# A change to a kernel

A Trainium2 kernel in raw Bass. Each change is traced through the code before it is run; then its result is given, and at the end why.

## The inputs

From the reference program:

~~~python
D_MODEL = 1024
BATCH = 1
SEQ = 512
DEPTH = 1
DEC_BATCH = 8
DEC_SEQ = 1
PAST_LEN = 2048
PAGE_SIZE = 128
HEAD_DIM = D_MODEL // 16
NSA_HEADS = 8
NSA_KV_HEADS = 2
NSA_GROUP = NSA_HEADS // NSA_KV_HEADS
MLSTM_HEADS = 4
POOL_GROUPS = 4
NSA_W = NSA_HEADS * HEAD_DIM
KV_W = NSA_KV_HEADS * HEAD_DIM
MLSTM_W = MLSTM_HEADS * HEAD_DIM
POOL_W = POOL_GROUPS * HEAD_DIM
MIX_W = NSA_W + MLSTM_W + POOL_W
IN_SPLITS = (NSA_W, 6 * KV_W, 3 * NSA_HEADS, 3 * MLSTM_W, 2 * MLSTM_HEADS, MLSTM_W, POOL_W)
IN_W = NSA_W + 6 * KV_W + 3 * NSA_HEADS + 3 * MLSTM_W + 2 * MLSTM_HEADS + MLSTM_W + POOL_W
CMP_STRIDE = 16
CMP_LEN = 2 * CMP_STRIDE
SLC_BLOCK = 64
SLC_RATIO = SLC_BLOCK // CMP_STRIDE
N_SEL = 16
WINDOW = 512
Q_BLOCK = 128
MLSTM_CHUNK = 64
POOL_WINDOWS = (2, 4, 8, 16)
POOL_STATE = 15
D_FF = 2816
FFN_CONV = 3
RMS_EPS = 1e-6
NEG = -1e30
FORCE = 1e6
kernel_name = 'hybrid_nsa_mlstm_pool_decoder_step'
~~~

The reference program's inputs, by name, type and shape:

~~~text
x_prompt: float32 [1, 512, 1024]
x_sample: float32 [8, 1, 1024]
cache_k: float32 [1, 160, 128, 2, 2, 64]
cache_v: float32 [1, 160, 128, 2, 2, 64]
cache_win_k: float32 [1, 8, 512, 2, 64]
cache_win_v: float32 [1, 8, 512, 2, 64]
state_mlstm_C: float32 [1, 8, 4, 64, 64]
state_mlstm_n: float32 [1, 8, 4, 64]
state_mlstm_m: float32 [1, 8, 4]
state_pool: float32 [1, 8, 15, 256]
state_ffn_conv: float32 [1, 8, 2, 5632]
page_table: int32 [8, 16]
c_prompt: float32 [1, 1024]
c_sample: float32 [8, 1024]
norm1_g: float32 [1, 1024]
norm2_g: float32 [1, 1024]
ada_w: float32 [1, 1024, 6144]
ada_b: float32 [1, 6144]
w_in: float32 [1, 1024, 2592]
nsa_cmp_pos: float32 [1, 2, 32, 64]
nsa_cmp_w: float32 [1, 2, 64, 64]
nsa_cmp_b: float32 [1, 2, 64]
mlstm_gate_b: float32 [1, 8]
pool_w: float32 [1, 4, 64, 64]
pool_scale: float32 [1, 256]
w_out: float32 [1, 1024, 1024]
ffn_w_up: float32 [1, 1024, 5632]
ffn_conv_w: float32 [1, 3, 5632]
ffn_conv_b: float32 [1, 5632]
ffn_w_down: float32 [1, 2816, 1024]
final_g: float32 [1024]
~~~

## The kernel

This version passes the check below. Parts that the changes do not touch are left out, as marked.

~~~python
from contextlib import ExitStack
import numpy as np
import concourse.bass as bass
from concourse import mybir
F32 = mybir.dt.float32
F32R = mybir.dt.float32r
I32 = mybir.dt.int32
ALU = mybir.AluOpType
ACT = mybir.ActivationFunctionType
AX = mybir.AxisListType.X
P = 128
D = 1024
KD = D // P
S = 512
NB = 8
T = S + NB
ST = S // P
HD = 64
G = 4
NH = 8
PAGE = 128
NPG = 16
NPHYS = 160
HALF = NPG // 2
NCB = 127
NCP = S // 16 - 1
NSB = 33
NSEL = 16
NCAND = NSB - 3
FF = 2816
FC = FF // P
SCALE = HD ** -0.5
NEG = -1e30
EPS = 1e-6
(T_Q, T_KC, T_VC, T_KS, T_KW, T_MK, T_MQ, T_MO, T_PU, T_G, T_VS, T_VW, T_MV) = (0, 4, 5, 6, 7, 8, 10, 12, 14, 16, 17, 18, 19)
# ... lines 36 to 38 left out
N_FM = 17
TH = T // 2
# ... lines 41 to 46 left out
    at, out = 0, {}
# ... lines 48 to 51 left out
PAR, NPAR = _layout([("g1", 8), ("ada_b", 48), ("c", 72), ("cw", 256), ("g2", 8), ("gf", 8), ("conv_w", 132), ("conv_b", 44),
# ... lines 53 to 56 left out
CON, NCON = _layout([("ident", 128), ("ones", 128), ("mean", 128), ("cq", 128), ("ct", 128), ("cadd", 124), ("cmul", 124),
# ... lines 58 to 63 left out
    for half in range(2):
# ... lines 65 to 125 left out
def trunk_kernel(nc, xT, wst, par_d, con_d, hot_d, ltri_d, pt_d, cacheA, cacheV, winK, winV, mC, mst, plst, ffst,
                 o_y, o_fm, o_vn, o_st, o_snv, o_wk, o_wv, o_C, o_m, o_pool, o_sC, o_sn, o_sm, o_spool, o_ffp, o_ffs):
    with ExitStack() as ctx:
        def sb(name, shape, dt=F32):
            return ctx.enter_context(nc.sbuf_tensor(name, shape, dt))
        def sem(name):
            return ctx.enter_context(nc.semaphore(name))
        base = -(-nc.sbuf_base // 32) * 32
        arena = sb("arena", [P, 30216 + NPG * P + NB])
        def at(name, col, shape, dt=F32):
# ... lines 136 to 140 left out
        pT = big[:, 0:17 * T].rearrange("p (t n) -> p t n", t=17)
# ... lines 142 to 145 left out
        kwin = big[:, 17 * T:17 * T + NB * S].rearrange("p (b n) -> p b n", b=NB)
# ... lines 147 to 155 left out
        sT = sb("sT", [P, N_FM, NB])
# ... lines 157 to 163 left out
        qs = sb("qs", [P, NB, NH])
        sall_all = arena[:, 30216:30216 + NPG * P + NB]
        w3 = at("w3", 30216, [P, 2, KD, P], F32R)
        sall = sall_all[0:64, :]
        scm = sb("scm", [64, P])
        vc = sb("vc", [P, NB, P])
# ... lines 170 to 176 left out
        qw, poolA, poolB, scs, _, sst = lay(0, [17 * P - 112, P, P, 2 * P, 256, 1024])
# ... lines 178 to 181 left out
        sn, gN, _, smr, cst = lay(27464, [1152, 96, 260, 214, 1024])
        gN = gN.rearrange("p (i n) -> p i n", i=ST)
        tmpv = cst
        KEEP = 4160
        kN, wj, dt_, wk, hN, _, stS = lay(KEEP, [1024, 1024, 1024, 512, 1024, 3 * D, 520])
        kN = kN.rearrange("p (t i n) -> p t i n", t=2, i=ST)
# ... lines 188 to 193 stand in the diff
        def lay_x(at, parts):
            out = []
            for n in parts:
                out.append(xf[:, at:at + n])
                at += n
# ... lines 199 to 207 stand in the diff
        res = res.rearrange("p (i n) -> p i n", i=ST)
        ee = ee.rearrange("p (h i) -> p h i", h=4)
        arg = arg.rearrange("p (t k h i) -> p t k h i", t=2, k=2, h=2)
        dec = dec.rearrange("p (t i) -> p t i", t=2)
        fin = fin.rearrange("p (t h i) -> p t h i", t=2, h=2)
# ... lines 213 to 220 left out
        pc = pc.rearrange("p (u n) -> p u n", n=32)
        swin, ptS = lay(12480 + 17 * T + NB * S, [520, (NPG + ST + 3) * 64])
        rank, simp, sel, ltri = lay(0, [NCAND * NCAND, 136, 4 * 32, 1024])
        sel = sel[0:64, :].rearrange("p (a n) -> p a n", a=4)
        below = ltri[0:64, :].rearrange("p (j i) -> p j i", i=NSB - 1)[:, 0:NCAND, 1:NCAND + 1]
# ... lines 226 to 236 left out
        kct = sb("kct", [P, P])
# ... lines 238 to 240 left out
        rT = sb("rT", [P, ST, 3, 4])
        enm = sb("enm", [P, ST, 4])
        d4 = sb("d4", [P, 8])
        mx = sb("mx", [P, 4, 32])
# ... lines 245 to 252 left out
        qc = sb("qc", [P, 16])
# ... lines 254 to 259 stand in the diff
        ps = ctx.enter_context(nc.psum_tensor("ps", [P, 8, 512], F32))
        def con_(name, a=0, b=None, rows=P):
            at, n = CON[name]
            return con[0:rows, at + a:at + (n if b is None else b)]
        def par_(name, a=0, b=None, lo=0, hi=P):
            at, n = PAR[name]
            return par[lo:hi, at + a:at + (n if b is None else b)]
        ident = con_("ident")
# ... lines 268 to 273 left out
        slot_done = sem("slot_done")
        item_done = sem("item_done")
        tokens_done, tokens_evac = sem("tokens_done"), sem("tokens_evac")
        h_hi, h_lo, hs_hi = sem("h_hi"), sem("h_lo"), sem("hs_hi")
        hot_landed, ltri_landed = sem("hot_landed"), sem("ltri_landed")
        f_ready, f_hi, f_lo = sem("f_ready"), sem("f_hi"), sem("f_lo")
        zero_done = sem("zero_done")
        table_landed = sem("table_landed")
        cache_landed = [sem(f"cache_landed{i}") for i in range(2)]
# ... lines 283 to 298 left out
        comp_done, pooled_ready = sem("comp_done"), sem("pooled_ready")
        blocks_done, blocks_evac = sem("blocks_done"), sem("blocks_evac")
        cmp_scored, cmp_evac, sst_moved = sem("cmp_scored"), sem("cmp_evac"), [sem(f"sst_moved{i}") for i in range(2)]
        cwT_done, cwT_evac, wq_done, qw_ready, scm_ready = (sem("cwT_done"), sem("cwT_evac"), sem("wq_done"), sem("qw_ready"),
                                                            sem("scm_ready"))
        kn_T, sn_T, g_T, kn_evac, sn_evac, g_exp = (sem("kn_T"), sem("sn_T"), sem("g_T"), sem("kn_evac"),
                                                    sem("sn_evac"), sem("g_exp"))
        az_ready, ln_ready, rows_ready, r_T, rt_evac = (sem("az_ready"), sem("ln_ready"), sem("rows_ready"), sem("r_T"),
# ... lines 307 to 313 stand in the diff
            sem("saz_ready"), sem("sln_ready"), sem("sexp_in"), sem("sexp_ready"), sem("srec_ready"))
        shm_ready, shT_done = sem("shm_ready"), sem("shT_done")
        csc_done, pcx_ready, pcx_exp, pc_ready = sem("csc_done"), sem("pcx_ready"), sem("pcx_exp"), sem("pc_ready")
# ... lines 317 to 319 left out
        u_done, st_ready, arg_ready, inter_ready = sem("u_done"), sem("st_ready"), sem("arg_ready"), sem("inter_ready")
# ... lines 321 to 326 stand in the diff
        y_ready, silu_in, silu_out, x_ready, out_ready = (sem("y_ready"), sem("silu_in"), sem("silu_out"), sem("x_ready"),
# ... lines 328 to 353 left out
        def windows_moved(eng):
            eng.wait_ge(wsc_evac, 3)
# ... lines 356 to 360 left out
        def _(sp):
# ... lines 362 to 386 left out
            half = 0
            for g in [*range(4), 16, 17, *range(4, 12), 18, *range(12, 16), *range(19, N_A + RAW)]:
                if g == 19:
# ... lines 390 to 393 left out
                    load_half(0)
                    half = 1
                load_slot(g)
                if g == 24:
                    sp.wait_ge(h_lo, KD)
                    sp.dma_start(hot[0:4, :], hot_d).then_inc(hot_landed, 16)
                    sp.wait_ge(rest_landed, 48)
                    sp.dma_start(vc[NCB:P, :, :], par_("bv", hi=1).unsqueeze(1).broadcast_to([1, NB, P])).then_inc(hot_landed, 16)
                if g == 19 or (half >= 2 and half < 2 * NB and g >= half + 22):
                    load_half(half)
                    half += 1
            sp.wait_ge(comp_done, 2 * NB)
            sp.wait_ge(slc_scored, 2 * NB)
            for b in range(0, NB, 4):
# ... lines 408 to 416 stand in the diff
                        sp.dma_start(vpages[b % 4 // 2][:, b % 2, half * HALF + j, :],
# ... lines 418 to 420 left out
            sp.wait_ge(wsc_done, 2)
# ... lines 422 to 424 left out
            sp.dma_start(o_fm, pT[:, T_KC:T_MK, 0:S]).then_inc(early_out, 16)
            sp.dma_start(o_vn, vn[:, :, :]).then_inc(early_out, 16)
            sp.dma_start(o_st, sT[:, :, :]).then_inc(early_out, 16)
            sp.dma_start(o_snv, sn[0:NB, 7 * P:9 * P]).then_inc(early_out, 16)
            sp.dma_start(o_pool, pT[:, T_PU:T_PU + 2, S - 15:S]).then_inc(early_out, 16)
# ... lines 430 to 485 left out
        def _(pool):
            G = nc.gpsimd
# ... lines 488 to 516 left out
        def _(pe):
# ... lines 518 to 647 left out
            pe.wait_ge(blocks_evac, NB)
            pe.wait_ge(cmp_evac, NB)
            pe.wait_ge(slc_evac, NE)
            for t in range(2):
# ... lines 652 to 657 stand in the diff
            for i in range(ST):
                last = nc.tensor.transpose(ps[:, 3, i * P:(i + 1) * P], pT[:, T_G, i * P:(i + 1) * P], ident)
            last.then_inc(g_T, 1)
            pe.wait_ge(pooled_ready, NB + 1)
            mm(ps[:, 6, 0:NCP], par_("cw", 0, P), pooled[:, 0, 0:NCP], start=True, stop=True)
            for j in range(4):
                mm(ps[strips[j], 6, P:2 * P], pooled[:, 1, 0:32], par_("cw", P, 2 * P), start=True, stop=False)
# ... lines 665 to 694 stand in the diff
                    pe.wait_ge(w_done, hh - 1)
                else:
                    pe.wait_ge(kn_evac, 1)
                for c in range(ST):
                    col = slice(c * P, (c + 1) * P)
                    last = mm(ps[:, 4 + hh % 2, col], pT[r, T_MK + t, col], pT[r, T_MQ + t, col], start=True, stop=True)
                last.then_inc(mscore_done, 1)
# ... lines 702 to 707 stand in the diff
                for c in range(ST):
# ... lines 709 to 718 left out
                last.then_inc(num_done, 1)
# ... lines 720 to 733 stand in the diff
                    raw_wait(pe, n)
                    for k in range(KD):
                        last = mm(ps[strips[k % 4], 2, i * P:(i + 1) * P], sc[:, k, :], raw_slot(n)[:, k, :], start=(k < 4), stop=(k >= 4))
                    last.then_inc(slot_done, 1)
            def triple_turn(g):
                pe.wait_ge(ada_copied, g + 1)
                if g == 0:
                    pe.wait_ge(g_exp, 1)
                for i in range(3):
# ... lines 743 to 783 stand in the diff
            chunk_scores(3)
            triple_turn(2)
# ... lines 786 to 788 left out
# ... lines 789 to 815 stand in the diff
# ... lines 816 to 824 left out
                nc.tensor.transpose(ps[0:NB, 7, 128:192], swin[0:64, S:S + NB], ident[0:64, 0:64]).then_inc(spT_done, 1)
# ... lines 826 to 858 left out
            def values(u):
# ... lines 860 to 868 left out
                for c in range(i + 1):
                    for g in range(2):
                        last = mm(ps[hr[g], bank, 0:P], vn[:, c, r * P + g * HD:r * P + (g + 1) * HD], prT[:, u % 2, g, c * P:(c + 1) * P],
                                  start=False, stop=(r == 1 and c == i))
                last.then_inc(pv_done, 1)
            def sample_values(b):
                pe.wait_ge(vcache_landed[b % 4], 16 * NPG * (b // 4 + 1))
                pe.wait_ge(vwin_landed[b % 2], 16 * (b // 2 + 1))
                cols = slice(b // 4 * 32, b // 4 * 32 + 32)
                parts = [(ptS[:, c, cols], vpages[b % 4 // 2][:, b % 2, c, :]) for c in range(NPG)]
                parts += [(ptS[:, NPG + c, cols], vwin[:, b % 2, c, :]) for c in range(ST)]
# ... lines 880 to 926 left out
        def _(act):
            A = nc.scalar.activation
            chain = [0]
            def link(ins):
                chain[0] += 1
                ins.then_inc(act_step, 1)
                act.wait_ge(act_step, chain[0])
# ... lines 934 to 989 left out
            def step(ev):
# ... lines 991 to 1053 left out
                elif ev[0] == "blocks":
                    act.wait_ge(blocks_done, ev[1] + 1)
                    A(vc[0:NCB, ev[1], :], ps[0:NCB, 5, 0:P], ACT.Identity).then_inc(blocks_evac, 1)
                elif ev == ("cmp", NB - 1):
                    act.wait_ge(cmp_scored, NB)
                    A(scm[:, 0:NCB], ps[0:64, 7, 0:NCB], ACT.Identity, bias=ssx[:, 14:15]).then_inc(scm_ready, 1)
                elif ev == ("rows",):
                    act.wait_ge(az_ready, 1)
                    link(A(lfo[0:4, :], lfo[0:4, :], ACT.Exp, scale=-1.0))
                    A(lfo[0:4, :], lfo[0:4, :], ACT.Ln, bias=1.0).then_inc(ln_ready, 1)
# ... lines 1064 to 1066 left out
            for t in range(2):
# ... lines 1068 to 1087 stand in the diff
                for c in range(ST):
                    last = A(dt_[:, hh % 2, c, :], dt_[:, hh % 2, c, :], ACT.Exp, bias=rT[:, c, 0, hh:hh + 1])
                last.then_inc(dt_done, 1)
            def window_read(q):
                act.wait_ge(wsc_done, q + 1)
# ... lines 1093 to 1099 stand in the diff
                act.wait_ge(arg_ready, t + 1)
                for a in range(2):
                    A(dec[hr[a], t, :], arg[hr[a], t, 0, a, :], ACT.Exp)
                A(fin[:, t, :, :], arg[:, t, 1, :, :], ACT.Exp).then_inc(inter_ready, 1)
            def triple_read(g):
                act.wait_ge(slot_done, N_A + 3 * g + 3)
                if g >= 2:
                    act.wait_ge(ada_turned, g - 1)
                A(modg[:, g % 2, :], ps[:, 2, 0:3 * P], ACT.Identity).then_inc(ada_copied, 1)
# ... lines 1109 to 1138 stand in the diff
            for k in range(NU + 3):
                if k >= 3:
# ... lines 1141 to 1145 left out
                    A(prT[:, v % 2, :, 0:n], ps[:, 4:6, 0:n], ACT.Identity).then_inc(pt_act, 1)
# ... lines 1147 to 1233 left out
        def _(dve):
            V = nc.vector
            chain = [0]
            def link(ins):
                chain[0] += 1
                ins.then_inc(dve_step, 1)
                dve.wait_ge(dve_step, chain[0])
# ... lines 1241 to 1391 left out
            for b in range(NB):
# ... lines 1393 to 1395 left out
                    dve.wait_ge(blocks_done, b - 1)
# ... lines 1397 to 1403 stand in the diff
                elif b == 4:
# ... lines 1405 to 1410 left out
            dve.wait_ge(cmp_evac, NB)
# ... lines 1412 to 1421 stand in the diff
                two = slice(2 * t, 2 * t + 2)
                V.tensor_tensor(arg[:, t, 0, :, :], ee[:, two, 1:ST], ee[:, two, 0:ST - 1], ALU.subtract)
                V.scalar_tensor_tensor(arg[:, t, 1, :, :], ee[:, two, 0:ST - 1], -1.0, rT[:, 1:ST, 2, two].rearrange("p i h -> p h i"),
                                       ALU.mult, ALU.subtract).then_inc(arg_ready, 1)
            def weighted(hh):
                dve.wait_ge(dt_done, hh + 1)
                dve.wait_ge(mscore_done, hh + 1)
                dve.wait_ge(kn_evac, 1)
                if hh >= 2:
                    dve.wait_ge(u_done, hh - 1)
                V.tensor_tensor(wj[:, hh % 2, :, :], ps[:, 4 + hh % 2, :].rearrange("p (i n) -> p i n", i=ST), dt_[:, hh % 2, :, :], ALU.mult)
                V.tensor_tensor(wk[:, hh % 2, :, :], kN[:, hh // 2, :, hr[hh % 2]],
                                dt_[:, hh % 2, :, P - 1].unsqueeze(2).broadcast_to([P, ST, HD]), ALU.mult).then_inc(w_done, 1)
                dve.wait_ge(w_done, hh + 1)
            def states(t):
                dve.wait_ge(u_done, 2 * t + 2)
                dve.wait_ge(inter_ready, t + 1)
                link(V.tensor_copy(stS[:, t, 0, :], ps[:, 1, 0:65]))
                for c in range(1, ST):
                    last = V.scalar_tensor_tensor(stS[:, t, c, :], stS[:, t, c - 1, :], dec[:, t, c - 1:c], ps[:, 1, c * 65:c * 65 + 65],
                                                  ALU.mult, ALU.add)
                    if c < ST - 1:
                        link(last)
                last.then_inc(st_ready, 1)
                dve.wait_ge(st_ready, t + 1)
            def head_result(hh):
                dve.wait_ge(num_done, hh + 1)
                bank = (6, 0)[hh % 2]
                link(V.tensor_tensor(inter[:, 1:ST, :], ps[:, bank, 260:455].rearrange("p (i n) -> p i n", i=ST - 1),
                                     fin[:, hh // 2, hh % 2, :].unsqueeze(2).broadcast_to([P, ST - 1, 65]), ALU.mult))
                link(V.tensor_tensor(res[:, :, :], ps[:, bank, 0:260].rearrange("p (i n) -> p i n", i=ST), inter[:, :, :], ALU.add))
                link(V.scalar_tensor_tensor(d4[:, 4:8], res[:, :, HD], -1.0, res[:, :, HD], ALU.mult, ALU.max))
                link(V.tensor_tensor(d4[:, 4:8], d4[:, 4:8], enm[:, :, hh], ALU.max))
                link(V.reciprocal(d4[:, 4:8], d4[:, 4:8]))
                V.tensor_tensor(hN[:, :, hh * HD:(hh + 1) * HD], res[:, :, 0:HD], d4[:, 4:8].unsqueeze(2).broadcast_to([P, ST, HD]),
                                ALU.mult).then_inc(num_evac, 1)
                dve.wait_ge(num_evac, hh + 1)
# ... lines 1459 to 1468 stand in the diff
            def samples_window_max():
                windows_moved(dve)
                link(V.tensor_reduce(ssx[:, 3:4], swin[0:64, 0:T], AX, ALU.max))
                V.tensor_scalar(ssx[:, 4:5], ssx[:, 3:4], -SCALE, None, ALU.mult).then_inc(sx_in, 1)
# ... lines 1473 to 1481 left out
            def samples_decay():
                dve.wait_ge(sln_ready, 1)
                link(V.scalar_tensor_tensor(mv[:, 1:2], mv[:, 1:2], 0.0, mv[:, 4:5], ALU.min, ALU.subtract))
                link(V.tensor_tensor(mv[:, 2:3], mv[:, 1:2], par_("mm"), ALU.add))
                link(V.tensor_tensor(mv[:, 3:4], mv[:, 2:3], mv[:, 0:1], ALU.max))
                V.tensor_tensor(mv[:, 8:9], mv[:, 0:1], mv[:, 3:4], ALU.subtract)
                V.tensor_tensor(mv[:, 9:10], mv[:, 2:3], mv[:, 3:4], ALU.subtract)
# ... lines 1489 to 1497 stand in the diff
            def prompt_cmp_scores():
                dve.wait_ge(csc_done, 1)
                madd = con_("cadd").rearrange("p (i n) -> p i n", i=ST).unsqueeze(1).broadcast_to([P, 2, ST, NCP])
                for g in range(2):
                    for half in range(2):
                        s4 = ps[:, half, 0:16 * NCP].rearrange("p (a i m) -> p a i m", a=2, i=ST)[:, :, :, g * NCP:(g + 1) * NCP]
                        u = 16 * g + 8 * half
                        p4 = pc[:, u:u + 8, 0:NCP].rearrange("p (a i) n -> p a i n", a=2)
# ... lines 1506 to 1514 stand in the diff
            link(V.memset(swin[0:64, 0:1], NEG))
            V.tensor_copy(every[:, 24:152].rearrange("p (e n) -> p e n", e=4)[:, :, 0:8], ident[0:8, 0:8].unsqueeze(1).broadcast_to([8, 4, 8]))
            V.tensor_copy(pick[:, 7:71:8], ident[0:8, 0:8])
            link(V.tensor_reduce(own[:, :], ident.rearrange("p (a n) -> p a n", a=4), AX, ALU.add))
# ... lines 1519 to 1578 stand in the diff
            g0 = gN[:, :, 0:22:3].rearrange("p i h -> p h i")
# ... lines 1580 to 1583 left out
            dve.wait_ge(hT_done, 1)
            windows_moved(dve)
            V.tensor_tensor(mix[:, 4:6, 0:S], ps[:, 4:6, :], pT[:, T_MO:T_MO + 2, 0:S], ALU.mult).then_inc(mmix_ready, 1)
# ... lines 1587 to 1777 left out
    def put(name, a, rows=P):
        at, n = CON[name]
# ... lines 1780 to 1805 left out
    kc, vc, ks, vs, kw, vw = np.split(kv, 6, axis=1)
    cols = np.concatenate([q, kc, vc, ks, kw, mk, mq, mo, pu, gates, vs, vw, mv_], axis=1)
    rows = np.concatenate([w_out[:512].reshape(2, G, HD, D).transpose(1, 0, 2, 3).reshape(512, D), w_out[512:]])
# ... lines 1809 to 1814 left out
    def put(name, a, rows=slice(0, P)):
        at, n = PAR[name]
# ... lines 1817 to 1847 left out
    put("mm", np.tile(np.asarray(w["state_mlstm_m"])[0].T.reshape(32, 1), (4, 1)))
# ... lines 1849 to 1885 left out
    res = run_bass_kernel_spmd(nc, [arrays], core_ids=[0]).results[0]
# ... lines 1887 to 1889 left out
    kc, vc, ks, kw = (heads(o["kv_fm"][:, i].T) for i in range(4))
# ... lines 1891 to 1911 left out
~~~

## The check

Each version is built for the chip and then run in the instruction-level simulator with its race detector on. The run must end, and the outputs must be finite and agree with the reference within bounds. A version can fail by a data race, a semaphore race, a deadlock, NaN or inf, wrong values, a read of memory that it has not written, or a refusal by the build. The simulator fills memory that was never written with NaN and refuses most reads of bytes that still belong to an earlier tile. The race detector takes semaphore waits and drains, with what follows from them, as order. Queue order serves between TensorE's matmuls and transposes, except in the row-tile case below; on another engine it does not order a compute instruction's write after an earlier compute instruction's read, whatever the distance. It also counts as data races, when nothing orders them, two engines on one PSUM bank and 32-partition quadrant, reads included; two matmuls from different row tiles of one tiling mode into one bank and quadrant; and two Pool instructions in which different Q7 cores both read or both write the same 16 partitions, the cores being counted from each operand's start partition. A wait on an engine's compute instruction covers its earlier compute instructions. Most reads of SBUF or PSUM bytes last written under another tensor's name are refused, padding included.

## Change 1, to the kernel above

~~~diff
--- before.py
+++ after.py
@@ -188,6 +188,7 @@
         wj = wj.rearrange("p (a i n) -> p a i n", a=2, i=ST)
         dt_ = dt_.rearrange("p (a i n) -> p a i n", a=2, i=ST)
         wk = wk.rearrange("p (a i n) -> p a i n", a=2, i=ST)
+        bc = [dt_[:, 0], dt_[:, 1], hN[:, 0:S].rearrange("p (i n) -> p i n", i=ST), hN[:, S:2 * S].rearrange("p (i n) -> p i n", i=ST)]
         hN = hN.rearrange("p (i n) -> p i n", i=ST)
         stS = stS.rearrange("p (t i n) -> p t i n", t=2, i=ST)
         xf = x[:, :, :].rearrange("p k n -> p (k n)")
@@ -199,9 +200,9 @@
             return out
         grow, mro, hot, md, pc, psum4, t16, res, mds, ee, arg, dec, fin, own, wsel = lay_x(
             0, [S, S, HOT, 2 * S, 2 * (S + 16), 4 * 32, 32, 260, 16, 16, 24, 6, 12, 4, 32])
+        every, shm = arena[0:8, 28712:28712 + 152], smr[:, 0:HD]
+        cs, pick = pc[:, S + 16:2 * S + 32], arena[0:8, 2192:2192 + 71]
         ctmp, tmp, pc = xf[:, 0:D], pc[:, 0:S], pc[:, 0:32 * 32]
-        every, shm = arena[0:8, 28712:28712 + 152], smr[:, 0:HD]
-        cs, pick = arena[:, 2272:2272 + S + 16], arena[0:8, 2192:2192 + 71]
         md = md.rearrange("p (t n) -> p t n", t=2)
         mds = mds.rearrange("p (t n) -> p t n", t=2)
         psum4 = psum4.rearrange("p (k a n) -> p k a n", k=2, a=2)
@@ -254,6 +255,7 @@
         shh = sb("shh", [P, 16])
         fold = sb("fold", [P, 32])
         place = arena[:, 28712:28896]
+        bmax = arena[0:64, 28904:28944]
         strips = [slice(32 * j, 32 * j + 32) for j in range(4)]
         sg = sb("sg", [64, 4])
         ssx = sb("ssx", [64, 16])
@@ -307,7 +309,8 @@
                                                         sem("rt_evac"))
         act_step = sem("act_step")
         bc_evac = sem("bc_evac")
-        bc_done, mscore_done, dmask_done, dt_done, w_done = (sem("bc_done"), sem("mscore_done"), sem("dmask_done"),
+        spread = nc.dram_tensor("gate_rows", (4, S), F32).ap()
+        bc_landed, mscore_done, dmask_done, dt_done, w_done = ([sem(f"bc_landed{i}") for i in range(2)], sem("mscore_done"), sem("dmask_done"),
                                                              sem("dt_done"), sem("w_done"))
         num_done, num_evac, hT_done, mmix_ready = sem("num_done"), sem("num_evac"), sem("hT_done"), sem("mmix_ready")
         saz_ready, sln_ready, sexp_in, sexp_ready, srec_ready = (
@@ -321,6 +324,7 @@
         ada_copied, ada_turned, mods_ready = sem("ada_copied"), sem("ada_turned"), sem("mods_ready")
         pool_ready, pool_mm, side_mix = sem("pool_ready"), sem("pool_mm"), sem("side_mix")
         snew_done, wsc_done, wsc_evac, sg_exp = sem("snew_done"), sem("wsc_done"), sem("wsc_evac"), sem("sg_exp")
+        gates_done, imp_moved = sem("gates_done"), sem("imp_moved")
         sx_in, sx_out, imp_in, imp_done, sp_ready, spT_done, spT_evac = (
             sem("sx_in"), sem("sx_out"), sem("imp_in"), sem("imp_done"), sem("sp_ready"), sem("spT_done"), sem("spT_evac"))
         spv_done, soT_done, mix_ready = sem("spv_done"), sem("soT_done"), sem("mix_ready")
@@ -408,9 +412,16 @@
                 sp.dma_start(kwin[:, b:b + 4, :], winK[:, b:b + 4, :]).then_inc(win_landed, 16)
             sp.wait_ge(pooled_ready, NB)
             sp.dma_start(ltri[0:64, :], ltri_d).then_inc(ltri_landed, 16)
+            sp.wait_ge(rows_ready, 1)
+            sp.dma_start(spread, mro[0:4, :]).then_inc(hot_landed, 16)
+            sp.wait_ge(hot_landed, 32)
             sp.wait_ge(slot_done, N_A)
+            for hh in range(2):
+                sp.dma_start(bc[hh], spread[hh:hh + 1, :].broadcast_to([P, S]).rearrange("p (i n) -> p i n", i=ST)).then_inc(bc_landed[0], 16)
             for g in range(N_A + RAW, N_A + RAW + EXTRA):
                 load_slot(g)
+            for hh in range(2, 4):
+                sp.dma_start(bc[hh], spread[hh:hh + 1, :].broadcast_to([P, S]).rearrange("p (i n) -> p i n", i=ST)).then_inc(bc_landed[1], 16)
             def load_values(b):
                 for half in range(2):
                     for j, pg in enumerate(page_numbers(2 * b + half)):
@@ -652,6 +663,10 @@
                 for i in range(ST):
                     last = nc.tensor.transpose(ps[:, 4 + t, i * P:(i + 1) * P], pT[:, T_MK + t, i * P:(i + 1) * P], ident)
             last.then_inc(kn_T, 1)
+            pe.wait_ge(rows_ready, 1)
+            for i in range(ST):
+                last = nc.tensor.transpose(ps[:, 1, P + i * 96:P + (i + 1) * 96], grow[0:96, i * P:(i + 1) * P], ident[0:96, 0:96])
+            last.then_inc(r_T, 1)
             for c, t in enumerate([T_MQ, T_MQ + 1, T_MK, T_MK + 1, T_G]):
                 last = nc.tensor.transpose(ps[0:NB, c // 4, (c % 4) * P:(c % 4 + 1) * P], sT[:, t, :], ident)
             last.then_inc(sn_T, 1)
@@ -665,30 +680,52 @@
             for j in range(4):
                 last = mm(ps[strips[j], 6, P:2 * P], con_("ones", 0, 32, 1), par_("bv", hi=1), start=False, stop=True)
             last.then_inc(blocks_done, 1)
-            pe.wait_ge(rows_ready, 1)
-            pe.wait_ge(sn_evac, 1)
-            pe.wait_ge(pooled_ready, NB + 2)
-            for h in range(NH):
-                mm(ps[0:64, 2, 400:403], pick[:, 7 - h:71 - h], sn[0:NB, 6 * P + 64 + 3 * h:6 * P + 67 + 3 * h], start=(h == 0), stop=(h == NH - 1))
-            for i in range(ST):
-                last = nc.tensor.transpose(ps[:, 2, i * 96:(i + 1) * 96], grow[0:96, i * P:(i + 1) * P], ident[0:96, 0:96])
-            last.then_inc(r_T, 1)
+            def gate_columns():
+                pe.wait_ge(sn_evac, 1)
+                pe.wait_ge(blocks_evac, NB + 1)
+                pe.wait_ge(pooled_ready, NB + 2)
+                for h in range(NH):
+                    last = mm(ps[0:64, 6, 400:403], pick[:, 7 - h:71 - h], sn[0:NB, 6 * P + 64 + 3 * h:6 * P + 67 + 3 * h],
+                              start=(h == 0), stop=(h == NH - 1))
+                last.then_inc(gates_done, 1)
+            def block_sums():
+                pe.wait_ge(imp_in, 1)
+                pe.wait_ge(scm_ready, 1)
+                mm(ps[0:64, 7, 0:NCB], con_("grp", rows=64), scm[:, 0:NCB], start=True, stop=True).then_inc(imp_done, 1)
+            def sample_rows():
+                pe.wait_ge(sg_exp, 1)
+                mm(ps[0:64, 6, 384:384 + NB], qs[:, :, :], sT[:, T_KS, :], start=True, stop=True)
+                mm(ps[0:64, 6, 384 + NB:384 + 2 * NB], qs[:, :, :], sT[:, T_KW, :], start=True, stop=True)
+                for hh in range(4):
+                    sel = every[:, 24 - 8 * hh:24 - 8 * hh + P]
+                    two = sn[0:NB, 0:512].rearrange("p (t h d) -> p t h d", t=2, h=4)[:, :, hh, :]
+                    mm(ps[:, 6, 0:P].rearrange("p (t d) -> p t d", t=2), sel, two, start=(hh == 0), stop=(hh == 3))
+                for hh in range(4):
+                    sel = every[:, 24 - 8 * hh:24 - 8 * hh + P]
+                    mm(ps[:, 6, P:P + 2], sel, sn[0:NB, 6 * P + hh:6 * P + hh + 33:32], start=(hh == 0), stop=(hh == 3))
+                for hh in range(4):
+                    sel = every[:, 24 - 8 * hh:24 - 8 * hh + P]
+                    last = mm(ps[:, 6, P + 2:P + 66], sel, sn[0:NB, 512 + hh * HD:512 + (hh + 1) * HD], start=(hh == 0), stop=(hh == 3))
+                last.then_inc(snew_done, 1)
+            def compressed_scores():
+                pe.wait_ge(sn_evac, 1)
+                pe.wait_ge(rt_evac, 1)
+                pe.wait_ge(blocks_evac, NB + 1)
+                for c in range(4 * ST):
+                    r, i = c // ST, c % ST
+                    at = (c % 8) * 2 * NCP
+                    last = mm(ps[:, r // 2, at:at + 2 * NCP], pT[:, r, i * P:(i + 1) * P], kct[:, 64:64 + 2 * NCP],
+                              start=True, stop=True)
+                last.then_inc(csc_done, 1)
             def window_scores(q):
                 if q == 0:
                     pe.wait_ge(win_landed, 32)
-                    pe.wait_ge(ada_copied, 2)
+                    pe.wait_ge(imp_moved, 1)
                 else:
                     pe.wait_ge(wsc_evac, q)
                 for j in range(4):
-                    last = mm(ps[strips[j], 2, :], qs[:, 4 * q:4 * q + 4, :], kwin[:, 4 * q + j, :], start=True, stop=True)
+                    last = mm(ps[strips[j], 7, :], qs[:, 4 * q:4 * q + 4, :], kwin[:, 4 * q + j, :], start=True, stop=True)
                 last.then_inc(wsc_done, 1)
-            def row_broadcast(hh):
-                if hh:
-                    pe.wait_ge(bc_evac, hh)
-                else:
-                    pe.wait_ge(scm_ready, 1)
-                    pe.wait_ge(hot_landed, 32)
-                mm(ps[:, 7, :], hot[0:4, hh * P:(hh + 1) * P], mro[0:4, :], start=True, stop=True).then_inc(bc_done, 1)
             def chunk_scores(hh):
                 r, t = hr[hh % 2], hh // 2
                 if hh >= 2:
@@ -702,6 +739,8 @@
             NUM = (6, 0)
             def inside(hh):
                 pe.wait_ge(w_done, hh + 1)
+                if hh == 0:
+                    pe.wait_ge(pcx_ready, 1)
                 if hh >= 2:
                     pe.wait_ge(num_evac, hh - 1)
                     pe.wait_ge(st_ready, 1)
@@ -720,14 +759,10 @@
             def window_rows():
                 pe.wait_ge(wsc_evac, 2)
                 for q in range(2):
-                    last = mm(ps[32 * q:32 * q + 32, 2, :], wsel[:, :], sst[:, q * S:(q + 1) * S], start=True, stop=True)
+                    last = mm(ps[32 * q:32 * q + 32, 7, :], wsel[:, :], sst[:, q * S:(q + 1) * S], start=True, stop=True)
                 last.then_inc(wsc_done, 1)
             def triple(g):
-                if g == 0:
-                    pe.wait_ge(rt_evac, 1)
-                elif g == 2:
-                    windows_moved(pe)
-                else:
+                if g:
                     pe.wait_ge(ada_copied, g)
                 for i in range(3):
                     n = N_A + 3 * g + i
@@ -743,41 +778,20 @@
                     at = (3 * g + i) * 9
                     last = mm(ps[:, 3, at:at + 9], modg[:, g % 2, i * P:(i + 1) * P], fold[:, 0:9], start=True, stop=True)
                 last.then_inc(ada_turned, 1)
-            row_broadcast(0)
+            triple(0)
+            compressed_scores()
+            gate_columns()
             chunk_scores(0)
-            pe.wait_ge(blocks_evac, NB + 1)
-            mm(ps[0:64, 6, 384:384 + NB], qs[:, :, :], sT[:, T_KS, :], start=True, stop=True)
-            mm(ps[0:64, 6, 384 + NB:384 + 2 * NB], qs[:, :, :], sT[:, T_KW, :], start=True, stop=True)
-            for hh in range(4):
-                sel = every[:, 24 - 8 * hh:24 - 8 * hh + P]
-                two = sn[0:NB, 0:512].rearrange("p (t h d) -> p t h d", t=2, h=4)[:, :, hh, :]
-                mm(ps[:, 6, 0:P].rearrange("p (t d) -> p t d", t=2), sel, two, start=(hh == 0), stop=(hh == 3))
-            for hh in range(4):
-                sel = every[:, 24 - 8 * hh:24 - 8 * hh + P]
-                mm(ps[:, 6, P:P + 2], sel, sn[0:NB, 6 * P + hh:6 * P + hh + 33:32], start=(hh == 0), stop=(hh == 3))
-            for hh in range(4):
-                sel = every[:, 24 - 8 * hh:24 - 8 * hh + P]
-                last = mm(ps[:, 6, P + 2:P + 66], sel, sn[0:NB, 512 + hh * HD:512 + (hh + 1) * HD], start=(hh == 0), stop=(hh == 3))
-            last.then_inc(snew_done, 1)
-            triple(0)
+            sample_rows()
+            block_sums()
             chunk_scores(1)
-            pe.wait_ge(sn_evac, 1)
-            for c in range(4 * ST):
-                r, i = c // ST, c % ST
-                at = (c % 8) * 2 * NCP
-                last = mm(ps[:, r // 2, at:at + 2 * NCP], pT[:, r, i * P:(i + 1) * P], kct[:, 64:64 + 2 * NCP],
-                          start=True, stop=True)
-            last.then_inc(csc_done, 1)
             triple_turn(0)
-            row_broadcast(1)
+            window_scores(0)
             triple(1)
-            window_scores(0)
-            row_broadcast(2)
-            triple_turn(1)
             inside(0)
             window_scores(1)
             chunk_scores(2)
-            row_broadcast(3)
+            triple_turn(1)
             window_rows()
             inside(1)
             triple(2)
@@ -789,27 +803,24 @@
             triple_turn(3)
             triple(4)
             inside(2)
+            triple_turn(4)
             inside(3)
-            pe.wait_ge(imp_in, 1)
-            pe.wait_ge(bc_evac, 4)
-            mm(ps[0:64, 7, 0:NCB], con_("grp", rows=64), scm[:, 0:NCB], start=True, stop=True).then_inc(imp_done, 1)
-            triple_turn(4)
             triple(5)
             across(2)
             across(3)
             triple_turn(5)
             triple(6)
+            pe.wait_ge(pool_ready, 1)
             pe.wait_ge(num_evac, 4)
-            for t in range(2):
-                for i in range(ST):
-                    last = nc.tensor.transpose(ps[:, 4 + t, i * P:(i + 1) * P], hN[:, i, t * P:(t + 1) * P], ident)
-            last.then_inc(hT_done, 1)
-            pe.wait_ge(pool_ready, 1)
             for t in range(2):
                 mm(ps[:, t, :], par_("pw", t * P, (t + 1) * P), md[:, t, :], start=True, stop=True)
                 last = mm(ps[:, 6, t * NB:(t + 1) * NB], par_("pw", t * P, (t + 1) * P), mds[:, t, :], start=True, stop=True)
             last.then_inc(pool_mm, 1)
             triple_turn(6)
+            for t in range(2):
+                for i in range(ST):
+                    last = nc.tensor.transpose(ps[:, 4 + t, i * P:(i + 1) * P], hN[:, i, t * P:(t + 1) * P], ident)
+            last.then_inc(hT_done, 1)
             triple(7)
             triple_turn(7)
             def sample_flips():
@@ -1068,20 +1079,20 @@
                 last = A(kN[:, t, :, :], ps[:, 4 + t, :].rearrange("p (i n) -> p i n", i=ST), ACT.Identity)
             last.then_inc(kn_evac, 1)
             act.wait_ge(sn_T, 1)
+            r4 = ps[:, 1, P:P + ST * 96].rearrange("p (i g n) -> p i g n", i=ST, g=3)
+            A(rT[:, :, :, :], r4[:, :, :, 0:4], ACT.Identity)
+            A(enm[:, :, :], r4[:, :, 1, 0:4], ACT.Exp, scale=-1.0).then_inc(rt_evac, 1)
+            act.wait_ge(sx_in, 1)
+            A(scm[:, 0:NCB], scm[:, 0:NCB], ACT.Exp, bias=ssx[:, 1:2], scale=SCALE, accum_out=ssx[:, 2:3]).then_inc(sx_out, 1)
             A(sn[0:NB, 0:512], ps[0:NB, 0, :], ACT.Identity)
             last = A(sn[0:NB, 6 * P:7 * P], ps[0:NB, 1, 0:P], ACT.Identity)
             last.then_inc(sn_evac, 1)
-            act.wait_ge(g_T, 1)
-            A(gN[:, :, :], ps[:, 3, :].rearrange("p (i n) -> p i n", i=ST)[:, :, 64:88], ACT.Exp, scale=-1.0).then_inc(g_exp, 1)
             act.wait_ge(blocks_done, NB + 1)
             for g in range(2):
                 A(kct[hr[g], 64 + g * NCP:64 + (g + 1) * NCP], ps[hr[g], 6, 0:NCP], ACT.Identity, bias=par_("bk", lo=hr[g].start, hi=hr[g].stop))
             A(vcp[:, :], ps[:, 6, P:2 * P], ACT.Identity).then_inc(blocks_evac, 1)
-            act.wait_ge(r_T, 1)
-            r4 = ps[:, 2, 0:ST * 96].rearrange("p (i g n) -> p i g n", i=ST, g=3)
-            A(rT[:, :, :, :], r4[:, :, :, 0:4], ACT.Identity)
-            A(sg[:, 0:3], ps[0:64, 2, 400:403], ACT.Exp, scale=-1.0).then_inc(sg_exp, 1)
-            A(enm[:, :, :], r4[:, :, 1, 0:4], ACT.Exp, scale=-1.0).then_inc(rt_evac, 1)
+            act.wait_ge(g_T, 1)
+            A(gN[:, :, :], ps[:, 3, :].rearrange("p (i n) -> p i n", i=ST)[:, :, 64:88], ACT.Exp, scale=-1.0).then_inc(g_exp, 1)
             act.wait_ge(rt_evac, 1)
             def weights(hh):
                 act.wait_ge(dmask_done, hh + 1)
@@ -1093,7 +1104,7 @@
                 if q == 0:
                     for moved in sst_moved:
                         act.wait_ge(moved, 64 * NB // 2)
-                A(sst[:, q * S:(q + 1) * S], ps[:, 2, :], ACT.Identity).then_inc(wsc_evac, 1)
+                A(sst[:, q * S:(q + 1) * S], ps[:, 7, :], ACT.Identity).then_inc(wsc_evac, 1)
             def load_weights(g):
                 act.dma_start(raw_slot(g), wst[g, :, :].rearrange("p (k n) -> p k n", k=KD)).then_inc(landed(g), 16)
             def factors(t):
@@ -1109,30 +1120,30 @@
                 for n in range(N_A + 3 * g, N_A + 3 * g + 3):
                     if n in BEFORE:
                         load_weights(BEFORE.index(n))
+            triple_read(0)
             weights(0)
-            act.wait_ge(sx_in, 1)
-            A(scm[:, 0:NCB], scm[:, 0:NCB], ACT.Exp, bias=ssx[:, 1:2], scale=SCALE, accum_out=ssx[:, 2:3]).then_inc(sx_out, 1)
-            triple_read(0)
+            act.wait_ge(gates_done, 1)
+            A(sg[:, 0:3], ps[0:64, 6, 400:403], ACT.Exp, scale=-1.0).then_inc(sg_exp, 1)
             weights(1)
-            triple_read(1)
             factors(0)
             window_read(0)
+            triple_read(1)
             weights(2)
             window_read(1)
+            weights(3)
+            factors(1)
+            act.wait_ge(wsc_done, 3)
+            A(swin[0:64, 1:S], ps[0:64, 7, 1:S], ACT.Identity).then_inc(wsc_evac, 1)
+            triple_read(2)
             act.wait_ge(pcx_ready, 1)
             A(pc[:, :, 0:NCP], pc[:, :, 0:NCP], ACT.Exp).then_inc(pcx_exp, 1)
-            weights(3)
-            act.wait_ge(wsc_done, 3)
-            A(swin[0:64, 1:S], ps[0:64, 2, 1:S], ACT.Identity).then_inc(wsc_evac, 1)
-            triple_read(2)
-            factors(1)
             triple_read(3)
             act.wait_ge(sx_in, 2)
+            A(sall[:, :], sall[:, :], ACT.Exp, bias=ssx[:, 7:8], scale=SCALE, accum_out=ssx[:, 8:9]).then_inc(sx_out, 1)
+            triple_read(4)
+            act.wait_ge(sx_in, 3)
             A(swin[0:64, 0:T], swin[0:64, 0:T], ACT.Exp, bias=ssx[:, 4:5], scale=SCALE, accum_out=ssx[:, 5:6]).then_inc(sx_out, 1)
-            triple_read(4)
             triple_read(5)
-            act.wait_ge(sx_in, 3)
-            A(sall[:, :], sall[:, :], ACT.Exp, bias=ssx[:, 7:8], scale=SCALE, accum_out=ssx[:, 8:9]).then_inc(sx_out, 1)
             triple_read(6)
             triple_read(7)
             NU = len(UNITS)
@@ -1397,7 +1408,9 @@
                 V.tensor_tensor(pooled[:, b % 2, 0:NCB], poolA.rearrange("p k n -> p (k n)")[:, 0:NCB],
                                 poolB.rearrange("p k n -> p (k n)")[:, 1:NCB + 1], ALU.add).then_inc(pooled_ready, 1)
                 dve.wait_ge(pooled_ready, b + 1)
-                if b == 1:
+                if b < 2:
+                    trailing_sums(b)
+                elif b == 2:
                     gate_rows()
                 elif b == 3:
                     prompt_sums(0)
@@ -1412,10 +1425,10 @@
             link(V.memset(kct[:, 64:64 + 2 * NCP], 0.0))
             V.tensor_tensor(pooled[:, :, 0:NCP], psum4[:, :, 0, 0:NCP], psum4[:, :, 1, 1:NCP + 1], ALU.add).then_inc(pooled_ready, 1)
             def masked_rows(hh):
-                dve.wait_ge(bc_done, hh + 1)
-                V.tensor_tensor(dt_[:, hh % 2, :, :], ps[:, 7, :].rearrange("p (i n) -> p i n", i=ST),
-                                con_("ct").unsqueeze(1).broadcast_to([P, ST, P]), ALU.add).then_inc(dmask_done, 1)
-                V.tensor_copy(ee[:, hh, :], ps[:, 7, P - 1:S:P]).then_inc(bc_evac, 1)
+                dve.wait_ge(bc_landed[hh // 2], 32)
+                V.tensor_copy(ee[:, hh, :], bc[hh][:, :, P - 1]).then_inc(bc_evac, 1)
+                dve.wait_ge(bc_evac, hh + 1)
+                V.tensor_tensor(dt_[:, hh % 2, :, :], bc[hh], con_("ct").unsqueeze(1).broadcast_to([P, ST, P]), ALU.add).then_inc(dmask_done, 1)
             def exponents(t):
                 dve.wait_ge(bc_evac, 2 * t + 2)
                 dve.wait_ge(rt_evac, 1)
@@ -1459,10 +1472,15 @@
             def samples_cmp_max():
                 link(V.tensor_reduce(ssx[:, 0:1], scm[:, 0:NCB], AX, ALU.max))
                 V.tensor_scalar(ssx[:, 1:2], ssx[:, 0:1], -SCALE, None, ALU.mult).then_inc(sx_in, 1)
-            def samples_cmp_weights():
+            def samples_block_max():
+                for moved in sst_moved:
+                    dve.wait_ge(moved, 64 * NB // 2)
+                V.tensor_reduce(bmax[:, 0:32], sall[:, 0:NPG * P].rearrange("p (n k) -> p n k", k=64), AX, ALU.max)
+            def samples_output_gates():
                 dve.wait_ge(sg_exp, 1)
                 link(V.tensor_scalar(sg[:, 0:3], sg[:, 0:3], 1.0, None, ALU.add))
                 link(V.reciprocal(sg[:, 0:3], sg[:, 0:3]))
+            def samples_cmp_weights():
                 dve.wait_ge(sx_out, 1)
                 link(V.reciprocal(ssx[:, 9:10], ssx[:, 2:3]))
                 V.tensor_scalar(scm[:, 0:NCB], scm[:, 0:NCB], ssx[:, 9:10], None, ALU.mult).then_inc(imp_in, 1)
@@ -1489,9 +1507,8 @@
                 V.tensor_scalar(mv[:, 10:11], mv[:, 3:4], -1.0, None, ALU.mult).then_inc(sexp_in, 1)
             def samples_new():
                 dve.wait_ge(snew_done, 1)
-                for moved in sst_moved:
-                    dve.wait_ge(moved, 64 * NB // 2)
                 link(V.tensor_tensor(sall[:, NPG * P:NPG * P + NB], ps[0:64, 6, 384:384 + NB], con_("newm", rows=64), ALU.add))
+                V.tensor_copy(bmax[:, 32:40], sall[:, NPG * P:NPG * P + NB])
                 V.tensor_copy(smr[:, 0:P], ps[:, 6, 0:P])
                 V.tensor_copy(smr[:, 144:210], ps[:, 6, P:P + 66])
                 link(V.tensor_tensor(swin[0:64, S:T], ps[0:64, 6, 384 + NB:384 + 2 * NB], con_("newm", rows=64), ALU.add))
@@ -1506,9 +1523,11 @@
                         last = V.tensor_tensor(p4, s4, madd, ALU.add)
                 link(last)
                 link(V.tensor_reduce(mx[:, 0, :], pc[:, :, 0:NCP], AX, ALU.max))
+                link(V.tensor_scalar(mx[:, 0, :], mx[:, 0, :], NEG / 10, None, ALU.max))
                 V.tensor_tensor(pc[:, :, 0:NCP], pc[:, :, 0:NCP], mx[:, 0, :].unsqueeze(2).broadcast_to([P, 32, NCP]), ALU.subtract)\
                     .then_inc(pcx_ready, 1)
             dve.wait_ge(scm_ready, 1)
+            samples_cmp_max()
             dve.wait_ge(pooled_ready, NB + 1)
             link(V.memset(every[:, :], 0.0))
             link(V.memset(pick[:, :], 0.0))
@@ -1519,60 +1538,61 @@
             link(V.tensor_tensor(wsel.rearrange("p (a n) -> p a n", a=4), fold[:, :].rearrange("p (a n) -> p a n", a=4),
                                  own.unsqueeze(2).broadcast_to([P, 4, 8]), ALU.mult))
             V.memset(inter[:, 0, :], 0.0).then_inc(pooled_ready, 1)
+            def samples_block_sums():
+                link(V.memset(simp[0:64, :], 0.0))
+                link(V.memset(sel[:, 2, :], 0.0))
+                link(V.tensor_tensor_scan(sel[:, 3, 0:NCAND], con_("ones", 0, NCAND, 64), con_("ones", 0, NCAND, 64), 0.0, ALU.add, ALU.mult))
+                dve.wait_ge(imp_done, 1)
+                V.tensor_copy(simp[0:64, 1:1 + NCB], ps[0:64, 7, 0:NCB]).then_inc(imp_moved, 1)
+            def samples_selection():
+                dve.wait_ge(imp_moved, 1)
+                link(V.tensor_reduce(sel[:, 0, 0:NCAND], simp[0:64, 4:124].rearrange("p (n r) -> p n r", r=4), AX, ALU.add))
+                link(V.tensor_tensor(sel[:, 0, 0:NCAND], sel[:, 0, 0:NCAND], simp[0:64, 8:125:4], ALU.add))
+                s_i = sel[:, 0, 0:NCAND].unsqueeze(1).broadcast_to([64, NCAND, NCAND])
+                s_j = sel[:, 0, 0:NCAND].unsqueeze(2).broadcast_to([64, NCAND, NCAND])
+                rk = rank[0:64, :].rearrange("p (j i) -> p j i", j=NCAND)
+                link(V.tensor_tensor(rk, s_i, s_j, ALU.is_ge))
+                dve.wait_ge(ltri_landed, 16)
+                link(V.tensor_tensor(rk, rk, below, ALU.mult))
+                link(V.tensor_reduce(sel[:, 0, 0:NCAND], rk, AX, ALU.add))
+                link(V.tensor_reduce(sel[:, 1, 0:NCAND], rk.rearrange("p j i -> p i j"), AX, ALU.add))
+                link(V.tensor_tensor(sel[:, 0, 0:NCAND], sel[:, 0, 0:NCAND], sel[:, 1, 0:NCAND], ALU.subtract))
+                link(V.tensor_tensor(sel[:, 0, 0:NCAND], sel[:, 0, 0:NCAND], sel[:, 3, 0:NCAND], ALU.subtract))
+                link(V.tensor_scalar(sel[:, 2, 1:1 + NCAND], sel[:, 0, 0:NCAND], float(NSEL - NSB) - 0.5, NEG, ALU.is_gt, ALU.mult))
+                s3 = sall[:, 0:NPG * P].rearrange("p (n k) -> p n k", k=64)
+                V.tensor_tensor(s3, s3, sel[:, 2, 0:32].unsqueeze(2).broadcast_to([64, 32, 64]), ALU.add)
+                link(V.tensor_tensor(bmax[:, 0:32], bmax[:, 0:32], sel[:, 2, 0:32], ALU.add))
+                link(V.tensor_reduce(ssx[:, 6:7], bmax[:, :], AX, ALU.max))
+                V.tensor_scalar(ssx[:, 7:8], ssx[:, 6:7], -SCALE, None, ALU.mult).then_inc(sx_in, 1)
             masked_rows(0)
-            samples_cmp_max()
-            samples_new()
-            prompt_cmp_scores()
             masked_rows(1)
             exponents(0)
+            samples_cmp_weights()
+            prompt_cmp_scores()
             weighted(0)
+            samples_new()
+            samples_block_sums()
+            weighted(1)
             masked_rows(2)
-            weighted(1)
+            masked_rows(3)
+            exponents(1)
+            samples_block_max()
+            samples_selection()
+            states(0)
+            weighted(2)
+            samples_window_max()
+            weighted(3)
+            head_result(0)
+            head_result(1)
+            states(1)
+            samples_output_gates()
+            link(V.tensor_scalar(scm[:, :], scm[:, :], sg[:, 0:1], None, ALU.mult))
             dve.wait_ge(g_exp, 1)
             link(V.tensor_scalar(gN[:, :, :], gN[:, :, :], 1.0, None, ALU.add))
             link(V.reciprocal(gN[:, :, :], gN[:, :, :]))
-            masked_rows(3)
-            exponents(1)
-            trailing_sums(0)
-            states(0)
-            weighted(2)
-            samples_window_max()
-            samples_cmp_weights()
-            head_result(0)
-            weighted(3)
-            head_result(1)
-            states(1)
-            trailing_sums(1)
-            link(V.memset(simp[0:64, :], 0.0))
-            link(V.memset(sel[:, 2, :], 0.0))
-            link(V.tensor_tensor_scan(sel[:, 3, 0:NCAND], con_("ones", 0, NCAND, 64), con_("ones", 0, NCAND, 64), 0.0, ALU.add, ALU.mult))
-            dve.wait_ge(imp_done, 1)
-            link(V.tensor_copy(simp[0:64, 1:1 + NCB], ps[0:64, 7, 0:NCB]))
-            link(V.tensor_reduce(sel[:, 0, 0:NCAND], simp[0:64, 4:124].rearrange("p (n r) -> p n r", r=4), AX, ALU.add))
-            link(V.tensor_tensor(sel[:, 0, 0:NCAND], sel[:, 0, 0:NCAND], simp[0:64, 8:125:4], ALU.add))
-            s_i = sel[:, 0, 0:NCAND].unsqueeze(1).broadcast_to([64, NCAND, NCAND])
-            s_j = sel[:, 0, 0:NCAND].unsqueeze(2).broadcast_to([64, NCAND, NCAND])
-            rk = rank[0:64, :].rearrange("p (j i) -> p j i", j=NCAND)
-            link(V.tensor_tensor(rk, s_i, s_j, ALU.is_ge))
-            dve.wait_ge(ltri_landed, 16)
-            link(V.tensor_tensor(rk, rk, below, ALU.mult))
-            link(V.tensor_reduce(sel[:, 0, 0:NCAND], rk, AX, ALU.add))
-            link(V.tensor_reduce(sel[:, 1, 0:NCAND], rk.rearrange("p j i -> p i j"), AX, ALU.add))
-            link(V.tensor_tensor(sel[:, 0, 0:NCAND], sel[:, 0, 0:NCAND], sel[:, 1, 0:NCAND], ALU.subtract))
-            link(V.tensor_tensor(sel[:, 0, 0:NCAND], sel[:, 0, 0:NCAND], sel[:, 3, 0:NCAND], ALU.subtract))
-            link(V.tensor_scalar(sel[:, 2, 1:1 + NCAND], sel[:, 0, 0:NCAND], float(NSEL - NSB) - 0.5, NEG, ALU.is_gt, ALU.mult))
-            s3 = sall[:, 0:NPG * P].rearrange("p (n k) -> p n k", k=64)
-            link(V.tensor_tensor(s3, s3, sel[:, 2, 0:32].unsqueeze(2).broadcast_to([64, 32, 64]), ALU.add))
-            link(V.tensor_reduce(ssx[:, 6:7], sall[:, :], AX, ALU.max))
-            V.tensor_scalar(ssx[:, 7:8], ssx[:, 6:7], -SCALE, None, ALU.mult).then_inc(sx_in, 1)
-            link(V.tensor_scalar(scm[:, :], scm[:, :], sg[:, 0:1], None, ALU.mult))
             head_result(2)
             head_result(3)
             dve.wait_ge(pcx_exp, 1)
-            for half in range(2):
-                p4 = pc[:, 16 * half:16 * half + 16, :].rearrange("p (a i) n -> p a i n", a=4)[:, :, :, 0:NCP]
-                mmul = con_("cmul").rearrange("p (i n) -> p i n", i=ST).unsqueeze(1).broadcast_to([P, 4, ST, NCP])
-                link(V.tensor_tensor(p4, p4, mmul, ALU.mult))
             link(V.tensor_reduce(mx[:, 1, :], pc[:, :, 0:NCP], AX, ALU.add))
             link(V.tensor_scalar(mx[:, 1, :], mx[:, 1, :], float(np.finfo(np.float32).tiny), None, ALU.max))
             link(V.reciprocal(mx[:, 2, :], mx[:, 1, :]))
~~~

### Trace

1. Hunks in order.
- `bc` names four [P, ST, 128] views: `dt_[:, 0]`, `dt_[:, 1]` and the two halves of `hN`.
- `cs` moves from arena 2272 to the upper half of the scratch `pc` in `x`.
- `bmax` is arena[0:64, 28904:28944].
- A DRAM tensor `spread` (4 x 512) appears. `bc_done` becomes the pair `bc_landed`. `gates_done` and `imp_moved` are new.
- SP: `mro[0:4]` goes to `spread` with `hot_landed` +16, then `wait_ge(hot_landed, 32)`, then four broadcast loads into `bc`.
- PE: row transposes move to bank 1 columns 128 to 512. Gate columns move to bank 6. Window scores and rows move from bank 2 to bank 7. `row_broadcast` goes. Triples, turns and final transposes are reordered.
- ACT: evacuations are reordered, and windows are read from bank 7.
- DVE: `trailing_sums` moves to b = 0 and 1, and `gate_rows` to b = 2. `masked_rows` reads SBUF. The block maximum is split, the `cmul` multiply goes, and a clamp at NEG/10 arrives.

2. Scratch addresses. `lay(27464, [1152, 96, 260, 214, 1024])` gives sn 27464 to 28616, gN to 28712, a gap to 28972 and smr to 29186. `place` ends at 28896 and `every` at 28864. `bmax` at 28904 to 28944 sits in the gap and overlaps neither. The old `pc` is 2 * 528 = 1056 wide and `cs` takes 528:1056, while `tmp` is 0:512. `cs` is bound before `pc` is cut to 1024, so its bounds hold.

3. Do the broadcast views collide? wj starts at 5184, dt_ at 6208, wk at 7232 and hN at 7744 to 8768. Each view is 512 wide. `masked_rows(0)` copies `bc[0][:, :, P - 1]` to `ee`, waits `bc_evac` 1, and then adds `ct` in place with identical patterns. `bc[2]` and `bc[3]` are in hN. The first hN write is in `head_result(0)`, which follows `weighted(3)`. That one waits `dt_done` 4, which needs `dmask_done` 4, after the last read. This is ordered.

4. dt_ half 0 is rewritten by `masked_rows(2)`. `weighted(0)` ends in `dve.wait_ge(w_done, hh + 1)`, so its reads are over. ACT's exp on that half precedes `dt_done` 1, which `weighted(0)` has waited for. Half 1 is the same with `weighted(1)`.

5. Bank 1: the transposes write columns 128 to 512 (P + 4 * 96 = 512), and the sn transpose of T_G writes columns 0 to 128. ACT waits `r_T`'s successor `sn_T` on the in-order PE before reading. `compressed_scores` waits `sn_evac`, `rt_evac` and `blocks_evac` NB + 1 before banks 0 and 1 are overwritten. Closed.

6. Bank 7: `block_sums` writes it after `imp_in` and `scm_ready`. DVE copies it out with `imp_moved`, and `window_scores(0)` waits `imp_moved` 1. `window_scores(1)` waits `wsc_evac` 1, and `window_rows` waits 2. Every turnover has its wait.

7. Is there a cycle around `imp_in`? PE runs triple(0), compressed scores, gate columns, chunk_scores(0), `sample_rows` (needs `sg_exp`) and block_sums. ACT does triple_read(0), weights(0), then gates. weights(0) needs `dmask_done` 1 from DVE, which needs `bc_landed[0]` 32. SP's loads wait only on `rows_ready`, `hot_landed` and `slot_done`. DVE's `imp_in` needs `sx_out` 1, which ACT signals early. DVE then takes `csc_done`, then weighted(0) with `mscore_done` 1, then `snew_done`. No printed cycle is seen.

8. Numerics of the dropped `cmul`: a fully masked row has a maximum near -1e30, clamped to -1e29. The difference is near -9e29 and its exp is 0. The sum 0 is clamped to tiny, so its reciprocal is finite. A row with a live entry keeps its own maximum. Correct.

9. Block maximum: adding a block's constant to `bmax` gives the maximum after masking, since the constant is uniform over 64 keys. Columns 32:40 come from `samples_new`, which runs before `samples_selection`. All 40 columns are written. The `s3` add is unlinked, but the last DVE instruction's `sx_in` comes later and covers it for ACT. `sx_in` order is cmp 1, sall 2, window 3 in ACT's waits, whereas DVE issues cmp, then samples_selection, then samples_window_max. These agree.

10. Count `hot_landed`. In the weight loop, at `g == 24`, `sp.dma_start(hot[0:4, :], hot_d).then_inc(hot_landed, 16)` gives 16, and the `vc[NCB:P, :, :]` load gives another 16. That branch is unchanged. The new line `sp.dma_start(spread, mro[0:4, :]).then_inc(hot_landed, 16)` is the third, for a total of 48. Its wait is `sp.wait_ge(hot_landed, 32)`. Is `g == 24` reached? The loop runs to N_A + RAW, and `g >= half + 22` must carry `half` on to 2 * NB = 16, so g goes well past 24. The first two increments exist.

11. What may meet 32? hot + vc, hot + spread, vc + spread, or partial counts of all three. The Trainium skill's DMA page says that DMAs from one queue are not FIFO in completion, and that transfers in flight sharing one semaphore let a later one's engine increments fill an earlier one's count. Is anything forcing hot and vc to be complete before spread is issued? SP itself never waits on `hot_landed` before. The only printed wait was PE's in `row_broadcast`, which is removed here, and it came later. `rows_ready`, `pooled_ready`, `comp_done` and `slc_scored` come from work not shown to read `hot` or vc's last row. Some lines are left out, so an earlier wait elsewhere cannot be excluded.

12. Consequence: in the usual timing hot and vc landed long ago, so the value is already 32 and the wait passes at once. The `bc` loads then read `spread` with only `slot_done` N_A between, which says nothing about that DMA. So the DRAM write and read are unordered as well: a data race, with unwritten DRAM possible. The ambiguous wait stands before those reads on the same queue.

13. Remaining place: `trailing_sums(0)` at b = 0 needs tile 14. Its body is left out. `gate_rows` at b = 2 follows a wait on `blocks_done` 1, which needs only the first block.

14. Weighing: every other place closes on printed lines. The count 32 against 48 is certain. With three unordered increments on one semaphore, the wait at 32 can be met by different ones, and it comes first in program order. The read of `spread` comes next, as a data race. The forecast is a semaphore race, with a data race the close second should hot and vc turn out to be ordered by unseen lines.

Verdict before the run: it fails with a semaphore race (chance of passing: 6 in 100).

### Result

The version failed with a semaphore race.

~~~text
SemaphoreRace: SP (I-1084) waits for semaphore $123 hot_landed >= 32, which can be met by SP (I-216) (incremented it to 16), SP (I-218) (incremented it to 32) and also by SP (I-218) (incremented it to 32), SP (I-1082) (incremented it to 48): on hardware the wait may pass after either.
~~~

## Trying a fix

Steps 10 to 12 found this fault: I-216 and I-218 are the `hot` and `vc` loads, I-1082 is the `spread` store, and I-1084 waits for 32 of 48. A repair must order the store after the first two and wait for all three.

~~~diff
--- before.py
+++ after.py
@@ -414,6 +414,7 @@
             sp.dma_start(ltri[0:64, :], ltri_d).then_inc(ltri_landed, 16)
             sp.wait_ge(rows_ready, 1)
+            sp.wait_ge(hot_landed, 32)
             sp.dma_start(spread, mro[0:4, :]).then_inc(hot_landed, 16)
-            sp.wait_ge(hot_landed, 32)
+            sp.wait_ge(hot_landed, 48)
             sp.wait_ge(slot_done, N_A)
             for hh in range(2):
~~~

The wait for 32 now stands before the third increment is issued, and 48 needs all three, so both counts are unambiguous. The broadcast loads follow the landed `spread`, and the `vc` row is ordered for later readers through `bc_landed`. No new cycle arises, as both early loads are already issued. The remaining risk is a second fault in the reordered banks, scratch or left-out bodies such as `trailing_sums`. Chance of passing: 77 in 100.

The patched version passed the check.

The run confirms that `hot_landed` is no longer ambiguous and that no second fault shows in the simulator; the patched version was not run on a chip. The patch cures the fault but adds more order than needed. The cause's "must order the store after the first two" is false: `wait_ge(hot_landed, 48)` alone needs all three increments. The wait for 32 puts the store after the two loads. That later readers of the `vc` row follow `bc_landed` rests partly on left-out lines.

## Why change 1 failed

The rule is that of the Trainium skill's DMA page: completion is not FIFO per issuing engine, and transfers in flight that share a semaphore can fill each other's count. Before the change, `hot_landed` had two increments on the printed lines, 32 in all, so PE's `wait_ge(hot_landed, 32)` in `row_broadcast` needed both.

On a chip, too, the changed wait is no proof of the store: if the old loads have landed, it passes at once and the broadcasts can read stale DRAM. That harm was not run.

The trace in hindsight. The forecast was right. Steps 10 and 11 decided it, with three increments, 48 in all, against a wait for 32. Step 5 holds: `sn_T` is incremented after the `r_T` transposes on PE, so ACT's wait on it covers them. Step 9 holds too: ACT's `sx_in` waits follow the order in which DVE issues the increments. Step 12's data race follows from the same wait, and the wait for 48 in the patched version closes it as well. Step 7 is false where it says that SP's loads wait only on `rows_ready`, `hot_landed` and `slot_done`: on SP's queue they also stand behind the earlier waits, among them `comp_done`, `slc_scored` and `pooled_ready`. Step 13 rests on the left-out body of `trailing_sums`, so step 14 goes too far where it says that every other place closes on printed lines. The result names only `hot_landed`; the pass settles the other doubts for the simulator.

To carry over. When a change adds a DMA to a semaphore that earlier DMAs already increment, total all increments and compare with the wait. A wait on that semaphore that is to prove the new DMA must count its increment. An increment that a `wait_ge` leaves out is safe when it is ordered after the wait or after the increments that the wait counts. A semaphore of its own for the new DMA keeps the counts apart.
